# A change to a kernel

A Trainium2 kernel in Tile. Each change is traced through the code before it is run; then its result is given, and at the end why.

## The inputs

From the reference program:

~~~python
D_MODEL = 1024
BATCH = 1
SEQ = 1024
DEPTH = 2
GRID_W = 64
CTX_LEN = 256
N_EVEN = (DEPTH + 1) // 2
N_ODD = DEPTH // 2
NORM_EPS = 1e-6
CONV_WIDTH = D_MODEL // 2
CONV_TAPS = 3
RWKV_HEAD = 64
RWKV_HEADS = (D_MODEL // 2) // RWKV_HEAD
RWKV_WIDTH = RWKV_HEADS * RWKV_HEAD
DECAY_LORA = 64
ICLR_LORA = 64
RWKV_GN_EPS = 64e-5
A_COLS = 4 * CONV_WIDTH
RWKV_SHIFT_COLS = 3 * RWKV_WIDTH + DECAY_LORA + ICLR_LORA
RWKV_SPLITS = (RWKV_WIDTH, 2 * RWKV_WIDTH, 3 * RWKV_WIDTH, 3 * RWKV_WIDTH + DECAY_LORA)
EV_PROJ = A_COLS + RWKV_SHIFT_COLS + RWKV_WIDTH
EV_MIX = CONV_WIDTH + RWKV_WIDTH
MLA_HEADS = 8
QK_NOPE = 128
QK_ROPE = 64
V_HEAD = 128
Q_LORA = 384
KV_LORA = 256
MLA_WIDTH = MLA_HEADS * V_HEAD
Z_OFF = Q_LORA + KV_LORA + QK_ROPE
OD_PROJ = Z_OFF + MLA_WIDTH
SM_SCALE = (QK_NOPE + QK_ROPE) ** -0.5
ROPE_THETA = 10000.0
ROPE_PAIRS = QK_ROPE // 4
Q_BLOCK = 128
kernel_name = 'hybrid_conv_rwkv7_mla_prefix_dit'
_first_inputs = setup_inputs
~~~

The reference program's inputs, by name, type and shape:

~~~text
x: float32 [1, 1024, 1024]
c: float32 [1, 1024]
ctx: float32 [1, 256, 1024]
c_ctx: float32 [1024]
ada_w: float32 [2, 1024, 3072]
ada_b: float32 [2, 3072]
norm_w: float32 [2, 1024]
ev_w_in: float32 [1, 1024, 4224]
ev_conv_w: float32 [1, 3, 512]
ev_mu: float32 [1, 1664]
ev_k_k: float32 [1, 512]
ev_k_a: float32 [1, 512]
ev_w0: float32 [1, 2, 512]
ev_w2: float32 [1, 2, 64, 512]
ev_a0: float32 [1, 2, 512]
ev_a2: float32 [1, 2, 64, 512]
ev_r_k: float32 [1, 8, 64]
ev_lnx_w: float32 [1, 512]
ev_lnx_b: float32 [1, 512]
ev_w_out: float32 [1, 1024, 1024]
od_w_in: float32 [1, 1024, 1728]
od_q_a_norm: float32 [1, 384]
od_kv_a_norm: float32 [1, 256]
od_w_qb: float32 [1, 384, 1536]
od_w_kvb: float32 [1, 256, 2048]
od_gq_nope: float32 [1, 128]
od_gq_rope: float32 [1, 64]
od_gk_nope: float32 [1, 128]
od_gk_rope: float32 [1, 64]
od_w_o: float32 [1, 1024, 1024]
~~~

## The kernel

This version passes the check below. Parts that the changes do not touch are left out, as marked.

~~~python
import math
from contextlib import ExitStack
import numpy as np
import concourse.bass as bass
import concourse.tile as tile
from concourse import mybir
F32 = mybir.dt.float32
F32R = mybir.dt.float32r
I32 = mybir.dt.int32
AF = mybir.ActivationFunctionType
ALU = mybir.AluOpType
ET = mybir.EngineType
PSUM = bass.MemoryType.PSUM
DRAM = bass.MemoryType.DRAM
P = 128
D = 1024
KT = 8
NCTX = 256
NLAT = 1024
T = NCTX + NLAT
NT = T // P
C = 64
NCH = T // C
NCC = NCTX // C
# ... lines 25 to 41 left out
STEPS = (list(range(NCH)), list(range(NCC - 1, -1, -1)) + list(range(NCH - 1, NCC - 1, -1)))
def build(ctx, tc, I, out, dbg=None):
    nc = tc.nc
    V, S, G, TE, SY = nc.vector, nc.scalar, nc.gpsimd, nc.tensor, nc.sync
    dbg = dbg or {}
    def f(t):
        return t.bitcast(F32)
    def dump(name, t):
        if name in dbg:
            SY.dma_start(out=dbg[name], in_=f(t))
    dram = ctx.enter_context(tc.tile_pool(name="dram", bufs=1, space=DRAM))
    const = ctx.enter_context(tc.tile_pool(name="const", bufs=1))
    rkv_d = [dram.tile([P, 4, T], F32, name=f"rkv_d{j}") for j in range(4)]
    mix_d = [dram.tile([P, 4, T], F32, name=f"mix_d{i}") for i in range(2)]
    zb_d, bon_d = (dram.tile([P, 4, T], F32, name=n) for n in ("zb_d", "bon_d"))
    y_d = dram.tile([5, P, 4, 4, C], F32, name="y_d")
# ... lines 58 to 64 stand in the diff
    bt_d = [dram.tile([2, 2, NCH, 32, 32], F32, name=f"bt_d{j}") for j in range(4)]
    cst = const.tile([P, NCST], F32, name="cst")
    vec = const.tile([P, NVEC], F32, name="vec")
    cT = const.tile([P, KT, 2], F32, name="cT")
    SY.dma_start(out=cT, in_=I["cT"])
    SY.dma_start(out=cst, in_=I["cst"])
    SY.dma_start(out=vec, in_=I["vec"])
    def vc(name, i=0, n=1):
        s = _VEC[name][0] + i
        return vec[:, s:s + n]
    def cc(name):
        s, n = _CST[name]
        return cst[:, s:s + n]
    ident, bones, sel = cc("ident"), cc("bones"), cc("sel")
    mask = cc("mask")
    ones = const.tile([P, P], F32, name="ones")
# ... lines 81 to 84 left out
    S.activation(sc, cT, AF.Tanh, scale=0.5)
    V.tensor_scalar(sc, sc, 0.5, 0.5, op0=ALU.mult, op1=ALU.add)
    V.tensor_tensor(sc, sc, cT, op=ALU.mult)
# ... lines 88 to 103 left out
    def rsqrt_steps(pool, y, v, shape, tag):
        t = pool.tile(shape, F32, tag=tag + "_t", name=tag + "_t") if pool else tag
        V.tensor_scalar(y.bitcast(I32), v.bitcast(I32), 1, None, op0=ALU.logical_shift_right)
# ... lines 107 to 112 left out
    def split(H, L, x, eng=V):
        S.copy(H, x)
        eng.tensor_tensor(L, x, f(H), op=ALU.subtract)
    adas = [const.tile([P, 24, 2], F32, name=f"ada{l}") for l in range(2)]
    gsc = [const.tile([P, KT, 2], F32, name=f"gsc{l}") for l in range(2)]
    def ada(l, part, wpool, pspool, wt, pst, cw, wb=1, dma=SY, ahead=None, ep=None):
# ... lines 119 to 123 left out
        for n in range(0, D, cw):
# ... lines 125 to 127 left out
            for kt in range(KT):
                g = kt % 4
                TE.matmul(ps[32 * g:32 * g + 32, 0:cw], scp[:, kt, :], w[:, kt, :], start=kt < 4, stop=kt >= 4,
                          tile_position=(0, 32 * g))
# ... lines 132 to 136 left out
            for m in range(nm):
                TE.matmul(ps[:, m, :], ev[:, m * P:(m + 1) * P], sel, start=True, stop=True)
            c0 = part * 8 + n // P
            V.tensor_tensor(adas[l][:, c0:c0 + nm, :].rearrange("p m s -> p s m"), ps.rearrange("p m s -> p s m"),
                            vc("adab", l * 24 + c0, nm).unsqueeze(1).broadcast_to([P, 2, nm]), op=ALU.add)
            if part == 1:
                V.scalar_tensor_tensor(gsc[l][:, c0 - 8:c0 - 8 + nm].rearrange("p m s -> p s m"),
                                       adas[l][:, c0:c0 + nm].rearrange("p m s -> p s m"), 1.0,
                                       vc("norm", l * 8 + c0 - 8, nm).unsqueeze(1).broadcast_to([P, 2, nm]),
# ... lines 146 to 153 left out
    def rms_steps(pool, pspool, sq, w, n=D, st=None, b=None, dgs=4):
        nt = w // P
        rows = sq.shape[0]
        if st is None:
            st = pspool.tile([P, 8], F32, tag="rbc", name="rst")
        for i in range(nt):
            TE.matmul(st[:, i:i + 1], sq[:, i * P:(i + 1) * P], ones[0:rows, 0:1], start=True, stop=True)
# ... lines 161 to 165 left out
        V.tensor_tensor(dg, ident.unsqueeze(1).broadcast_to([P, nt, P]), y[:, :nt].unsqueeze(2).broadcast_to([P, nt, P]),
# ... lines 167 to 170 left out
        TE.matmul(b[:, :w], ones, dg.rearrange("p a b -> p (a b)"), start=True, stop=True)
# ... lines 172 to 174 left out
    def squares(pool, acc, x, first, eng):
        sq = pool.tile([P, 2, 256], F32, tag="sq", name="sq")
        S.activation(sq, x, AF.Square)
        if first:
            eng.tensor_tensor(acc, sq[:, 0], sq[:, 1], op=ALU.add)
        else:
            eng.tensor_tensor(sq[:, 0], sq[:, 0], sq[:, 1], op=ALU.add)
            eng.tensor_tensor(acc, acc, sq[:, 0], op=ALU.add)
    def finished(pool, pspool, l, H, L, xs, acc, n0):
# ... lines 184 to 186 left out
        for i, x in enumerate(xs):
            V.tensor_tensor(x, x, bc.unsqueeze(1).broadcast_to([P, 2, 256]), op=ALU.mult)
            for e in range(2):
                kt = 2 * i + e
                g, b = gsc[l][:, kt, s:s + 1], adas[l][:, kt, s:s + 1]
                if e:
                    S.activation(x[:, e], x[:, e], AF.Identity, scale=g, bias=b)
# ... lines 194 to 198 left out
    def weights(pool, src, shape, tag, bufs=1, raw=None, size=None, dma=SY, eng=V):
        n = shape[1] * shape[2]
        w = pool.tile([P, size or n], F32, tag=raw or tag + "r", name=tag + "r", bufs=bufs)
        w = w[:, :n].rearrange("p (a b) -> p a b", a=shape[1])
        dma.dma_start(out=w, in_=src)
        def parts():
            wh = pool.tile(shape, F32R, tag=tag + "h", name=tag + "h")
            wl = pool.tile(shape, F32R, tag=tag + "l", name=tag + "l")
            split(wh, wl, w, eng)
            return wh, wl
        return parts
    def gemm3(ps, WH, WL, XH, XL, n):
        q = 0
        for kt in range(n):
            for w, x in ((WH, XH), (WH, XL), (WL, XH)):
                TE.matmul(ps, w(kt), x(kt), start=q == 0, stop=q == 3 * n - 1)
                q += 1
    hs = (slice(0, 64), slice(64, 128))
    pe = const.tile([P, 2, NCH, 4], F32, name="pe")
    ch0 = ExitStack()
    hp = ch0.enter_context(tc.tile_pool(name="h0", bufs=1, side="left"))
    H = hp.tile([P, KT, T], F32R, name="h0H")
    L = hp.tile([P, KT, T], F32R, name="h0L")
    c0 = ExitStack()
    pp = c0.enter_context(tc.tile_pool(name="pad", bufs=1, side="left"))
    ep = c0.enter_context(tc.tile_pool(name="e0p", bufs=1, side="left"))
    wp = c0.enter_context(tc.tile_pool(name="w0p", bufs=2, side="left"))
    pps = c0.enter_context(tc.tile_pool(name="p0ps", bufs=2, space=PSUM))
    psd = c0.enter_context(tc.tile_pool(name="d0ps", bufs=1, space=PSUM))
    order = [12, 4, 0, 8, 5, 1, 9, 13, 17, 18, 19, 20, 6, 2, 10, 14, 7, 3, 11, 21, 22, 23, 24, 15, 25, 26, 27, 28, 16, 29, 30, 31, 32]
    raw, cur = [], []
    def fetch(dma=S):
        if order:
            raw.append(weights(wp, I["w_in"][order.pop(0)], [P, KT, P], "w", dma=dma))
    def fetched():
        if raw:
            cur.append(raw.pop(0)())
    pads = []
    for i in range(2):
        t = pp.tile([P, T + 3], F32, name=f"pad{i}")
        pads.append(t)
# ... lines 240 to 247 left out
    psb = c0.enter_context(tc.tile_pool(name="prps", bufs=2, space=PSUM))
    psa = c0.enter_context(tc.tile_pool(name="psA", bufs=2, space=PSUM))
    psm = c0.enter_context(tc.tile_pool(name="psM", bufs=1, space=PSUM))
    with ExitStack() as c2:
        x2 = c2.enter_context(tc.tile_pool(name="x0b", bufs=2, side="right"))
        wad = c2.enter_context(tc.tile_pool(name="x0w", bufs=1, side="right"))
        c2.enter_context(tc.manual_schedule(engines={ET.PE, ET.DVE, ET.Pool}))
        xs = []
        for n0 in range(0, T, 256):
            x = x2.tile([P, KT, 256], F32, tag="x", name="x", bufs=5)
            SY.dma_start(out=x, in_=I["xT"][:, :, n0:n0 + 256])
            xs.append([x[:, i:i + 2] for i in range(0, KT, 2)])
# ... lines 260 to 264 left out
        for i in range(4):
            for e in range(2):
                ws[e].append(wad.tile([P, KT, 256], F32, tag="adaw", name="adaw", bufs=4))
# ... lines 268 to 274 left out
        for n, x in enumerate(xs):
            acc = accs[:, 2 * (n % 2):2 * (n % 2) + 2]
            sqs = []
            for i, t in enumerate(x):
                sqs.append(pads[i % 2][:, i // 2 * 512:i // 2 * 512 + 512].rearrange("p (a b) -> p a b", a=2))
# ... lines 280 to 283 left out
            for i in range(2):
                TE.matmul(st[:, 2 * n + i:2 * n + i + 1], acc[:, 0, i * P:(i + 1) * P], ones[:, 0:1], start=True, stop=True)
# ... lines 286 to 290 left out
        for n, t in enumerate(bank3):
            w = 4 if n < 2 else 2
            dg = pads[n % 2][:, n // 2 * 512:n // 2 * 512 + w * P].rearrange("p (a b) -> p a b", b=P)
            V.tensor_tensor(dg, ident.unsqueeze(1).broadcast_to([P, w, P]),
                            y[:, 4 * n:4 * n + w].unsqueeze(2).broadcast_to([P, w, P]), op=ALU.mult)
            TE.matmul(t[:, 0:w * P], ones, dg.rearrange("p a b -> p (a b)"), start=True, stop=True)
# ... lines 297 to 302 left out
        first = [[pps.tile([P, 512], F32, tag="p", name="p"), pps.tile([P, 512], F32, tag="p", name="p"),
# ... lines 304 to 306 left out
        def product(x, i, g):
            (wh, wl), ps, (n0, n1) = firsts[x], first[x][g], GROUPS[g]
            for kt in (2 * i, 2 * i + 1):
                for e, (w, h) in enumerate(((wh, H), (wh, L), (wl, H))):
                    TE.matmul(ps[:, :n1 - n0], w[:, kt, :], h[:, kt, n0:n1], start=kt + e == 0, stop=kt + e == 9)
        for i in range(4):
            rest = []
            for n, x in enumerate(xs):
# ... lines 315 to 317 left out
                for e in range(2):
# ... lines 319 to 321 left out
                    if n in MDA:
                        S.activation(h[:, e], t, AF.Identity, bias=b)
                        rest.append((V.scalar_tensor_tensor, (lo[:, e], t, b, f(h[:, e])), dict(op0=ALU.add, op1=ALU.subtract)))
                    else:
                        S.activation(t, t, AF.Identity, bias=b)
# ... lines 327 to 334 left out
                if i == 0 and n == SPLIT:
                    fetched()
                    firsts.append(cur.pop())
# ... lines 338 to 353 left out
    def pad_pieces(n0, n1):
        r = []
        for a, b, o in ((n0, min(n1, NCTX), 1), (max(n0, NCTX), n1, 2)):
            if a < b:
                r.append((a + o, a - n0, b - a))
        return r
    more = steps(*(ada(l, part, wp, psd, "ar", "d", P, dma=S) for l, part in ((0, 2), (1, 1), (1, 0), (1, 2))))
    def project(m):
        if first:
            if len(first) == 1:
                fetch()
            for ps, (n0, n1) in zip(first.pop(0), GROUPS):
# ... lines 366 to 368 left out
        for x, (n0, n1) in enumerate(GROUPS):
            ps = pps.tile([P, 512], F32, tag="p", name="p")
            for kt in range(KT):
                for e, (w, h) in enumerate(((wh, H), (wh, L), (wl, H))):
                    TE.matmul(ps[:, :n1 - n0], w[:, kt, :], h[:, kt, n0:n1], start=kt + e == 0, stop=kt + e == KT + 1)
# ... lines 374 to 406 left out
                n0, n1, ps = part
                for a, o, w in pad_pieces(n0, n1):
                    V.tensor_tensor(g[:, a - 1:a - 1 + w], ps[:, o:o + w], g[:, a - 1:a - 1 + w], op=ALU.mult)
            yield
        for part in project(20 + j * 4):
            if part:
                n0, n1, ps = part
                z = silu_ps(ps, n1 - n0)
                for a, o, w in pad_pieces(n0, n1):
                    V.scalar_tensor_tensor(z[:, o:o + w], z[:, o:o + w], 0.5, g[:, a - 1:a - 1 + w], op0=ALU.mult, op1=ALU.mult)
                (G if j == 3 else SY).dma_start(out=mix_d[0][:, j, n0:n1], in_=z)
            yield
    def zb(j):
        for part in project(13 + j):
            if part:
# ... lines 422 to 431 stand in the diff
        scanm = cc("scan")
        NB, N = 4, 256
        wl = lp.tile([P, T], F32R, name="wl")
        al = lp.tile([P, T], F32R, name="al")
        w2h, w2l = (lp.tile([P, 2, 2, P], F32R, name=n) for n in ("w2h", "w2l"))
        G.tensor_copy(w2l[64:128].rearrange("p a b c -> p (a b c)"), dv[64:128, 56:57].broadcast_to([64, 4 * P]))
        w2s = []
        Es = [bp.tile([P, NB, C + 1], F32, name=f"E{i}") for i in range(2)]
        for i in range(2):
            G.memset(Es[i][:, :, 0:1], 1.0)
        ready, done, turn = set(), [0] * 4, [0]
        def spare():
            turn[0] += 1
            if turn[0] % 2:
                return psm.tile([P, 512], F32, tag="m", name="m")
            return psd.tile([P, 512], F32, tag="d", name="m")
        LAG = 4
        def shifted(i):
# ... lines 450 to 476 left out
            if e == 1:
# ... lines 478 to 481 left out
                for n0, n1 in GROUPS:
# ... lines 483 to 485 left out
                    TE.matmul(ps[:, :n1 - n0], bones, sq[:, n0:n1], start=True, stop=True)
# ... lines 487 to 491 left out
            if e == 2:
                vt = ep.tile([P, T + 1], F32, tag="eb", name="vt")[:, 0:T].rearrange("p (m i) -> p m i", i=P)
                for m0 in range(0, NT, 4):
                    n = min(4, NT - m0)
                    ps = spare().rearrange("p (a b) -> p a b", b=P)
                    for m in range(n):
                        TE.transpose(ps[:, m, :], o[:, (m0 + m) * P:(m0 + m + 1) * P], ident)
# ... lines 499 to 501 left out
                for b in range(2):
                    for h in range(2):
                        SY.dma_start(out=v_d.rearrange("c p j w -> p c j w")[hs[h], b::2, j, :], in_=vt[hs[b], :, hs[h]])
# ... lines 505 to 512 left out
        cs = ExitStack()
# ... lines 514 to 516 left out
        def load_x(j, q):
            xs.append(bp.tile([P, 4, N], F32, tag="x", name="x", bufs=2))
            SY.dma_start(out=xs[-1], in_=rkv_d[j][:, :, q * N:q * N + N])
        def load_w2(j):
            w = lp.tile([P, 2, P], F32, tag="w2", name="w2")
            for e in range(2):
                SY.dma_start(out=w[hs[e]], in_=I["wa2"][e][:, :, j * P:(j + 1) * P])
            w2s.append(w)
        def split_w2():
            w = w2s.pop()
            for e in range(2):
                for h in range(2):
                    S.copy(w2h[hs[h], e], w[hs[e]])
                V.tensor_tensor(w2l[0:64, e], w[hs[e]], f(w2h[hs[e], e]), op=ALU.subtract)
        def unit(j, q):
            n0, c0 = q * N, q * NB
            bks, BKs, ARs = {}, {}, {}
            def decays(d):
# ... lines 535 to 539 left out
                for e, w in enumerate((wl, al)):
                    TE.matmul(ps[:, e], w2h[:, e, d, :], w[:, n0:n0 + N], start=True, stop=False)
                    TE.matmul(ps[:, e], w2l[:, e, d, :], w[:, n0:n0 + N], start=False, stop=True)
# ... lines 543 to 547 left out
                bk = bp.tile([P, NB, 2, C], F32, tag="bk", name="bk", bufs=2)
                S.activation(bk[:, :, 0], c3(t2), AF.Copy, bias=-0.5, scale=-0.5)
                S.activation(rev(bk[:, :, 1]), c3(t2), AF.Identity, bias=omhka[:, j:j + 1], scale=hka[:, j:j + 1])
                S.activation(E[:, :, 1:C + 1], c3(t1), AF.Exp, scale=-0.5 * KAPPA)
                S.activation(t1, t1, AF.Exp, scale=0.5 * KAPPA)
                S.copy(pe[:, d, c0:c0 + NB, j], E[:, :, C])
                bks[d] = bk, t1
            def operands(d):
# ... lines 556 to 561 left out
                AR = bp.tile([P, NB, 2, C], F32, tag="AR", name="AR", bufs=2)
                V.tensor_tensor(AR[:, :, 0], a, E[:, :, 0:C], op=ALU.mult)
                V.tensor_tensor(AR[:, :, 1], r, rev(E[:, :, 1:C + 1]), op=ALU.mult)
                V.tensor_tensor(bk[:, :, 0], bk[:, :, 0], a, op=ALU.mult)
                V.tensor_tensor(bk[:, :, 1], bk[:, :, 1], c3(x[:, 2]), op=ALU.mult)
                BK = bp.tile([P, NB, 2, C], F32, tag="BK", name="BK", bufs=2)
# ... lines 568 to 570 left out
                else:
                    V.tensor_tensor(BK, bk, c3(t1).unsqueeze(2).broadcast_to([P, NB, 2, C]), op=ALU.mult)
                BKs[d], ARs[d] = BK, AR
                if d:
                    kds = x[:, 2]
                    V.tensor_tensor(c3(kds), bks[0][0][:, :, 1], bks[1][0][:, :, 1], op=ALU.add)
                    V.scalar_tensor_tensor(kds, kds, vc("r_k", j), x[:, 1], op0=ALU.mult, op1=ALU.mult)
            def chunks(d):
                BK, AR = BKs[d], ARs[d]
                M = bp.tile([P, NB, 2, 3, C], F32, tag="M", name="M", bufs=2)
                pa = [psa.tile([P, NB, 2, C], F32, tag="A", name="A") for _ in range(2)]
                for c in range(NB):
                    for h in range(2):
                        TE.matmul(pa[h][:, c], BK[hs[h], c], AR[hs[h], c], start=True, stop=True, tile_position=(64 * h, 0))
                for h in range(2):
                    V.tensor_tensor(M[:, :, h, ::2], pa[h], mask[:, d * P:(d + 1) * P].rearrange("p (x w) -> p x w", x=2)
                                    .unsqueeze(1).broadcast_to([P, NB, 2, C]), op=ALU.mult)
                ps = psb.tile([P, NB, P], F32, tag="b", name="b")
# ... lines 589 to 601 stand in the diff
                TE.matmul(ps[:, :N], bones, x[:, 2], start=True, stop=True)
                V.tensor_tensor(x[:, 3], x[:, 3], ps[:, :N], op=ALU.mult)
                for h in range(2):
                    SY.dma_start(out=bon_d[hs[j % 2], j // 2 * 2 + h, n0:n0 + N], in_=x[hs[h], 3])
            return decays, operands, chunks, bonus
        def merge(j):
            turn[0] += 1
            if j == 3 and turn[0] % 2:
                t = psa.tile([P, 2, 2 * P], F32, tag="A", name="m").rearrange("p a b -> p (a b)")
            elif turn[0] % 2:
                t = psm.tile([P, 512], F32, tag="m", name="m")
            else:
                t = psb.tile([P, 512], F32, tag="b", name="m")
            return t[:, 0:320].rearrange("p (u t) -> p u t", t=32)
        def invert(j):
            eng = G if j < 3 else SY
            BL = vp.tile([4 * NCH, 2, 32, 32], F32, tag="vA", name="BL")
            for d in range(2):
                for h in range(2):
                    for b in range(2):
                        p0, r0 = (2 * d + h) * NCH, b * 32
                        eng.dma_start(out=BL[p0:p0 + NCH, b], in_=g2_d[d][:, h, r0:r0 + 32, j, r0:r0 + 32])
            tm = vp.tile([4 * NCH, 32 * 32], F32, tag="vB", name="tm")
            yield
            for q in range(1, 31):
# ... lines 627 to 629 left out
                V.tensor_tensor(tv, BL[:, :, q:q + 1, q + 1:32].broadcast_to([4 * NCH, 2, q, m]),
                                BL[:, :, 0:q, q:q + 1].broadcast_to([4 * NCH, 2, q, m]), op=ALU.mult)
# ... lines 632 to 635 left out
            BT = vp.tile([4 * NCH, 32, 32], F32, tag="vB", name="BT")
            V.tensor_copy(BT, BL[:, 0].rearrange("p s t -> p t s"))
            eng.dma_start(out=bi_d[j].rearrange("d h u b s t -> (d h u) b s t"), in_=BL)
            eng.dma_start(out=bt_d[j].rearrange("d h u s t -> (d h u) s t"), in_=BT)
# ... lines 640 to 642 left out
            def blocks(d):
                W = vp.tile([P, NCH, C], F32, tag=("vA", "vB")[d], name="W")
                if d and j == 3:
                    X, NQ = (vp2.tile([P, NCH, 32], F32, name=n) for n in ("X", "NQ"))
                else:
                    X, NQ = (vp.tile([P, NCH, 32], F32, tag=t, name=t) for t in ("X", "NQ"))
                for h, (rl, rh) in enumerate(rows):
                    eng.dma_start(out=NQ[rl], in_=g2_d[d][:, h, 0:32, j, 32:64].rearrange("u s t -> s u t"))
                    eng.dma_start(out=X[rl], in_=bt_d[j][d, h].rearrange("u s t -> s u t"))
                    for b, rb in enumerate((rl, rh)):
                        eng.dma_start(out=W[rb, :, b * 32:b * 32 + 32], in_=bi_d[j][d, h, :, b].rearrange("u s t -> s u t"))
                    G.memset(W[rh, :, 0:32], 0.0)
                return W, X, NQ
            ahead = [blocks(d) for d in range(2)] if j == 3 else []
            for d in range(2):
                W, X, NQ = ahead[d] if ahead else blocks(d)
                for _ in range((6, 3)[d] if j < 3 else PAUSE[d]):
                    yield
                for i, us in enumerate(halves):
                    ps = merge(j)
                    for rl, rh in rows:
                        for u in range(10):
                            TE.matmul(ps[rh, u, :], NQ[rl, us.start + u, :], X[rl, us.start + u, :], start=True, stop=True,
                                      tile_position=(rl.start, rh.start))
                    for rl, rh in rows:
                        S.copy(NQ[rh, us], ps[rh])
                    if i or j < 3:
                        yield
                for i, us in enumerate(halves):
                    ps = merge(j)
                    for rl, rh in rows:
                        for u in range(10):
                            TE.matmul(ps[rl, u, :], NQ[rh, us.start + u, :], W[rh, us.start + u, 32:64], start=True, stop=True,
                                      tile_position=(rh.start, rl.start))
                    for rl, rh in rows:
# ... lines 678 to 684 stand in the diff
            for job, tail in jobs:
                for n, _ in enumerate(job):
                    next(after, None)
                    yield
                    if tail and n == tail:
                        break
                yield from after
                if tail:
                    after = job
            yield from after
        def shifts(j):
            return [(shifted(i), 4) for i in (4 + j, j, 8 + j)]
        chain = overlapped([(shifted(12), 2)] + shifts(0) + shifts(1) + [(zb(0), 0), (conv(0), 0)] + shifts(2)
                           + [(zb(1), 0)] + shifts(3)
                           + [(t, 0) for t in (conv(1), zb(2), conv(2), zb(3), conv(3))])
        uo = [(j, q) for j in range(4) for q in range(5)]
        us = [unit(*u) for u in uo] + [None]
        inv = iter(())
        owed = paced = 0.0
        def step(rate):
# ... lines 705 to 708 left out
            for i in range(max(k, m)):
                advance(chain, i < k)
                advance(inv, i < m)
# ... lines 712 to 724 left out
        for n, (j, q) in enumerate(uo):
# ... lines 726 to 748 left out
            if q == 4:
                advance(inv, 99)
                inv = invert(j)
        cm.close()
        cb.close()
        vp2 = c1.enter_context(tc.tile_pool(name="inv2", bufs=1, side="right"))
        cs.enter_context(tc.manual_schedule(engines=INVM))
        owed = 0.0
        for n, _ in enumerate(inv):
# ... lines 758 to 762 left out
    c0.close()
    ch0.close()
    cw = ExitStack()
    wop = cw.enter_context(tc.tile_pool(name="wo", bufs=1, side="left"))
    def normalise(pool, y, eng, fine=False):
# ... lines 768 to 773 left out
        V.scalar_tensor_tensor(y3, m[:, 0].unsqueeze(2).broadcast_to([P, 16, C]), -1.0 / C, y3, op0=ALU.mult, op1=ALU.add)
# ... lines 775 to 780 left out
            if fine and i == 1:
                yield
        eng.tensor_tensor(y3, y3, m[:, 2].unsqueeze(2).broadcast_to([P, 16, C]), op=ALU.mult)
        yield o.rearrange("p (s h t) -> p s h t", s=2, h=2)
    def outputs(pool, q, bufs):
        n = slice(q * 256, q * 256 + 256)
        r = []
        for j in (0, 2):
            for src in (bon_d, zb_d):
                r.append(pool.tile([P, 2, 256], F32, tag="gn", name="gn", bufs=bufs))
                SY.dma_start(out=r[-1], in_=src[:, j:j + 2, n])
        return r
    def gated(pspool, y, j, o, bn, zt):
        ps = pspool.tile([P, 4, 2, C], F32, tag="g", name="g")
        for c in range(4):
# ... lines 796 to 802 stand in the diff
        V.scalar_tensor_tensor(zt, zt, 0.5, o, op0=ALU.mult, op1=ALU.mult)
    LATE = (1, 2, 3, 4)
    mq0 = cw.enter_context(tc.tile_pool(name="mq0", bufs=1, side="left"))
    mixes = {}
    def mix_load(pool, tag, e, q, j, bufs=2):
        w = pool.tile([P, 2, 256], F32, tag=tag, name=tag, bufs=bufs)
        SY.dma_start(out=w, in_=mix_d[e][:, j:j + 2, q * 256:q * 256 + 256])
        return w
    WH = [wop.tile([P, KT, P], F32R, name=f"woH{m}") for m in range(8)]
# ... lines 812 to 832 stand in the diff
        def split_out():
            parts = [(m, e) for m in range(8) for e in (slice(0, 4), slice(4, 8))]
            ws = []
            for i, (m, e) in enumerate(parts):
                for x, y in parts[i + len(ws):i + WRB]:
                    ws.append(gp.tile([P, 4, P], F32, tag="wr", name="wr", bufs=WRB))
                    SY.dma_start(out=ws[-1], in_=I["w_out"][x][:, y])
                if not i:
                    yield
                split(WH[m][:, e], WL[m][:, e], ws.pop(0))
                yield
        def early(q):
            r = outputs(gp, q, 4)
            for o in normalise(gp, ys[q], G, True):
                yield
            for x in range(2):
                yield from gated(psG, ys[q], 2 * x, o[:, x], *r[2 * x:2 * x + 2])
                G.dma_start(out=mix_d[1][:, 2 * x:2 * x + 2, q * 256:q * 256 + 256], in_=r[2 * x + 1])
                if x:
                    yield
        def ahead():
            mixes[0, 0] = [mq0.tile([P, 4, 256], F32R, tag=t, name=t) for t in ("mh", "ml")]
            ws = [mix_load(gp, "gn", 0, 0, j, 4) for j in (0, 2)]
            yield
            for j, w in zip((0, 2), ws):
                split(*(t[:, j:j + 2] for t in mixes[0, 0]), w)
                yield
        heads = [(j, h) for j in range(4) for h in range(2)]
        seen = {}
        side = split_out()
# ... lines 863 to 907 stand in the diff
                ys[q] = ys[0]
            yc = ys[q][:, c % 4]
            if c in seen:
                V.tensor_tensor(yc, yps[d], yc, op=ALU.add)
            else:
                S.copy(yc, yps[d])
            seen[c] = seen.get(c, 0) + 1
            if all(seen.get(4 * q + i) == 2 for i in range(4)):
                if q in LATE:
# ... lines 917 to 924 stand in the diff
                    load(d, n + NBUF - 1)
# ... lines 926 to 941 stand in the diff
    ops = ch1.enter_context(tc.tile_pool(name="wops", bufs=4, space=PSUM))
    gps = ch1.enter_context(tc.tile_pool(name="gnps", bufs=2, space=PSUM))
    H = hp.tile([P, KT, T], F32R, name="h1H")
    L = hp.tile([P, KT, T], F32R, name="h1L")
    early = {}
    EARLY, LAST = ((0, NCTX), (NCTX, 768)), (2, 3)
    def products1(wh, wl, n0, n1, pool=ops, tag="o"):
        ps = pool.tile([P, 512], F32, tag=tag, name="p")
        gemm3(ps[:, :n1 - n0], lambda kt: wh[:, kt, :], lambda kt: wl[:, kt, :],
              lambda kt: H[:, kt, n0:n1], lambda kt: L[:, kt, n0:n1], KT)
        return ps
    OUTM = {ET.PE}
    with ExitStack() as c1:
        mp = c1.enter_context(tc.tile_pool(name="mx", bufs=1, side="left"))
        mq = c1.enter_context(tc.tile_pool(name="mq", bufs=2, side="left"))
        gp = c1.enter_context(tc.tile_pool(name="mr", bufs=2, side="left"))
        aps = c1.enter_context(tc.tile_pool(name="adaps", bufs=2, space=PSUM))
        c1.enter_context(tc.manual_schedule(engines=OUTM))
        def mixed(x):
# ... lines 961 to 966 left out
            if (q, 0) not in mixes:
                put(0, [mix_load(gp, "gn", 0, q, j, GB) for j in (0, 2)])
            if q in LATE:
                y = gp.tile([P, 4, 4, C], F32, tag="gy", name="gy", bufs=1)
                SY.dma_start(out=y, in_=y_d[q])
                r = outputs(gp, q, GB)
# ... lines 973 to 983 left out
            else:
                ws = [mix_load(gp, "gn", 1, q, j, GB) for j in (0, 2)]
            put(1, ws)
            yield
        GB, XB, GE = 3, 6, (V, V)
# ... lines 989 to 991 left out
        after = iter(())
        advance(mixed(0), 99)
        for x, q in enumerate(quarters):
# ... lines 995 to 1000 left out
            for e in range(2):
                MH, ML = mixes[q, e]
                for m in range(8):
                    advance(after, AFTER.count(8 * e + m))
                    advance(nxt, NEXT[x].count(8 * e + m))
                    for kt in range(4):
                        for i, (w, y) in enumerate(((WH, MH), (WH, ML), (WL, MH))):
                            TE.matmul(ps[m // 2][:, m % 2], w[m][:, 4 * e + kt, :], y[:, kt, :],
                                      start=e + m % 2 + kt + i == 0, stop=e + m % 2 + kt + i == 7)
                    if e and m % 2:
                        xr = mp.tile([P, 2, 256], F32, tag="xr", name="xr", bufs=XB)
                        xs.append(xr)
# ... lines 1013 to 1018 left out
                    if x == 4 and e and m in (2, 4, 6):
                        for i in range(2):
                            c = slice(4 * i, 4 * i + 4)
                            w = gp.tile([P, 4, P], F32, tag="gn", name="wr", bufs=GB)
# ... lines 1023 to 1032 left out
    cw.close()
    dump("h1H", H)
    dump("h1L", L)
    if dbg.get("stop") == 2:
        if "x1" in dbg:
            SY.dma_start(out=dbg["x1"], in_=x1_d)
        ch1.close()
# ... lines 1040 to 1046 left out
    krp = ctx.enter_context(ExitStack()).enter_context(tc.tile_pool(name="kr", bufs=1, side="left"))
    kr1 = krp.tile([P, T], F32R, name="kr1")
    kr2 = krp.tile([P, T], F32R, name="kr2")
    clat = ExitStack()
    lat = clat.enter_context(tc.tile_pool(name="lat", bufs=1, side="left"))
# ... lines 1052 to 1057 left out
    with ExitStack() as c1:
        cp = ExitStack()
        p1 = cp.enter_context(tc.tile_pool(name="p1", bufs=1, side="left"))
        p2 = c1.enter_context(tc.tile_pool(name="p1b", bufs=2, side="right"))
        rps = c1.enter_context(tc.tile_pool(name="p1rp", bufs=2, space=PSUM))
        c1.enter_context(tc.manual_schedule(engines={ET.PE}))
# ... lines 1064 to 1072 left out
        def next_weights(n, s):
            for _ in range(n):
                if todo:
                    m = todo.pop(0)
                    loaded.append((m, weights(p2, I["od_in"][m], [P, KT, P], "w1", 2)))
# ... lines 1078 to 1081 left out
        def normalised(raw, acc, n, gains, dH, dL, n0, n1):
# ... lines 1083 to 1086 left out
            V.tensor_tensor(raw[:, 0:n, n0:n1], raw[:, 0:n, n0:n1], bc.unsqueeze(1).broadcast_to([P, n, w]), op=ALU.mult)
# ... lines 1088 to 1139 left out
        SY.dma_start(out=gcs, in_=I["rope"])
        grope = p1.tile([P, 2, 64], F32, name="grope")
        SY.dma_start(out=grope, in_=I["gqr"].broadcast_to([P, 2, 64]))
        for e in range(2):
            G.tensor_tensor(gcs[:, :, e, :], gcs[:, :, e, :], grope[:, e, :].unsqueeze(1).broadcast_to([P, 8, 64]), op=ALU.mult)
        G.tensor_copy(kr2[64:128, :], dv[64:128, 56:57].broadcast_to([64, T]))
        takes = {}
        for x, (m, (n0, n1)) in enumerate(units):
# ... lines 1148 to 1151 left out
            if (m, n0) == (AWT, NCTX):
                cp.close()
                rw = clat.enter_context(tc.tile_pool(name="a_w", bufs=1, side="left"))
# ... lines 1155 to 1168 left out
            if job:
                jobs.insert(0 if m == 5 else len(jobs), job)
    ch1.close()
    co = ExitStack()
    with ExitStack() as c1:
        kp = c1.enter_context(tc.tile_pool(name="a_kv", bufs=2, side="right"))
        qp = c1.enter_context(tc.tile_pool(name="a_q", bufs=5, side="right"))
        sp = c1.enter_context(tc.tile_pool(name="a_s", bufs=2, side="right"))
        cw = ExitStack()
        rp = cw.enter_context(tc.tile_pool(name="a_k", bufs=1, side="left"))
        rq = cw.enter_context(tc.tile_pool(name="a_r", bufs=1, side="left"))
        psS = c1.enter_context(tc.tile_pool(name="a_psS", bufs=1, space=PSUM))
        psT = c1.enter_context(tc.tile_pool(name="a_psT", bufs=2, space=PSUM))
        psO = c1.enter_context(tc.tile_pool(name="a_psO", bufs=1, space=PSUM))
# ... lines 1183 to 1187 left out
        def kprep(h):
# ... lines 1189 to 1209 left out
            for i in range(0, NT, 4):
                x, r = (a[:, i:min(i + 4, NT)] for a in (raw, rr))
                (V if i == 0 else G).tensor_tensor(x, x, r.unsqueeze(2).broadcast_to(list(x.shape)), op=ALU.mult)
            yield
            for i in range(0, NT, 4):
                n = min(4, NT - i)
                ps = psT.tile([P, 512], F32, tag="t", name="pk")
                for q in range(n):
                    TE.transpose(ps[:, q * P:(q + 1) * P], raw[:, i + q, :], ident)
# ... lines 1219 to 1222 left out
        def qprep(g, q0):
# ... lines 1224 to 1242 left out
            for a, w, e in ((256, 64, 2), (0, P, 0)):
                x = raw[:, :, a:a + 2 * w].rearrange("p i (h c) -> p i h c", h=2)
                (V if g == 0 else G).tensor_tensor(x, x, rr[:, :, e:e + 2].unsqueeze(3).broadcast_to([P, 4, 2, w]), op=ALU.mult)
# ... lines 1246 to 1257 left out
            for h in range(2):
                ps = psT.tile([P, 512], F32, tag="t", name="pq")
                for i in range(4):
                    TE.transpose(ps[:, i * P:(i + 1) * P], raw[:, i, h * P:(h + 1) * P], ident)
# ... lines 1262 to 1266 left out
            for i in range(4):
                TE.transpose(ps[:, i * P:(i + 1) * P], raw[:, i, 256:384], ident)
            for h in range(2):
                t = qt[2 * g + h, q0]
                S.copy(t[0:64, 2], ps[hs[h]])
                V.tensor_tensor(t[64:128, 2], ps[hs[h]], f(t[0:64, 2]), op=ALU.subtract)
# ... lines 1273 to 1275 left out
        def scores(h, n, i, b):
# ... lines 1277 to 1281 left out
            for e, (x, y) in enumerate(((q[:, 0, qs], kH), (q[:, 0, qs], kL), (q[:, 1, qs], kH),
                                        (q[:, 2, qs], kr1), (q[:, 2, qs], kr2))):
                TE.matmul(s, x, y[:, n0:n1], start=e == 0, stop=e == 4)
            if b == 1:
                mxs[i] = sp.tile([P, 10], F32, tag="mx", name="mx", bufs=4)
            V.tensor_reduce(mxs[i][:, b:b + 1], s, axis=mybir.AxisListType.X, op=ALU.max)
        def exps(h, n, i):
# ... lines 1289 to 1291 left out
            pt = sp.tile([P, T], F32, tag="p", name="p", bufs=4)
# ... lines 1293 to 1301 left out
        def transposed(h, n, k):
            ps = psT.tile([P, 2, 256], F32, tag="t", name="pT")
            for e in range(2):
                for i in range(2):
                    TE.transpose(ps[:, e, i * P:(i + 1) * P], pts[h, n, i][:, (2 * k + e) * P:(2 * k + e + 1) * P], ident)
            pH = sp.tile([P, 2, 256], F32R, tag="pH", name="pH", bufs=3)
            pL = sp.tile([P, 2, 256], F32R, tag="pL", name="pL", bufs=3)
            split(pH, pL, ps)
            pHL[k] = pH, pL
        def values(h, n, k):
            vH, vL = kv[h][2:4]
            o = po[:, n % 2, :]
            pH, pL = pHL[k]
            for e in range(2):
                for q_, (a, b) in enumerate(((vH, pH), (vH, pL), (vL, pH))):
                    TE.matmul(o, a[:, 2 * k + e, :], b[:, e, :], start=k + e + q_ == 0, stop=k + e + q_ == 7)
            if k == 4:
                oz = zts[h][:, n * 256:(n + 1) * 256]
                V.scalar_tensor_tensor(oz, oz, 0.5, o, op0=ALU.mult, op1=ALU.mult)
                if h < 7:
                    SY.dma_start(out=oz_d[h, :, n * 256:(n + 1) * 256], in_=oz)
                else:
                    c = slice(n * 256, n * 256 + 256)
                    split(OH[7][:, c], OL[7][:, c], oz)
        def load_z(h):
            zts[h] = sp.tile([P, NLAT], F32, tag="zt", name="zt", bufs=1)
# ... lines 1328 to 1332 left out
        c1.enter_context(tc.manual_schedule(engines=ATTM))
# ... lines 1334 to 1352 left out
        for x, (h, n) in enumerate(groups):
# ... lines 1354 to 1357 left out
            if (h, n) == (7, 0):
                cw.close()
                clat.close()
                op = co.enter_context(tc.tile_pool(name="o_p", bufs=2, side="left"))
# ... lines 1362 to 1365 left out
            for step in ORDER:
# ... lines 1367 to 1370 left out
                elif kind == "v":
                    values(h, n, *args)
# ... lines 1373 to 1388 left out
    with ExitStack() as c1:
        o2 = c1.enter_context(tc.tile_pool(name="o_q", bufs=3, side="right"))
        ops = c1.enter_context(tc.tile_pool(name="o_ps", bufs=4, space=PSUM))
# ... lines 1392 to 1404 left out
    co.close()
def _tables():
# ... lines 1407 to 1418 left out
    row = np.repeat(np.arange(NLAT // 64, dtype=f), 64)
    col = np.tile(np.arange(64, dtype=f), NLAT // 64)
    inv = f(10000.0) ** (-np.arange(16, dtype=f) / f(16))
    ang = np.stack([row[:, None] * inv, col[:, None] * inv], 1)
# ... lines 1423 to 1427 left out
def layout(I):
    I = {k: np.asarray(v) for k, v in I.items()}
    def ch(v):
        return v.reshape(-1, P).T
    def halves(v):
        return v.reshape(v.shape[:-1] + (2, 2, 16)).swapaxes(-3, -2).reshape(v.shape)
# ... lines 1434 to 1436 left out
    def rw(v, axis):
        v = np.moveaxis(v, axis, 0)
        v = v.reshape((2, 2, 2, 64) + v.shape[1:]).swapaxes(1, 2).reshape(v.shape)
# ... lines 1440 to 1442 left out
    X = np.concatenate([I["ctx"][0], I["x"][0]], 0)
# ... lines 1444 to 1452 left out
    def blocks(w, cols):
        k = w.shape[0] // P
# ... lines 1455 to 1458 left out
    W = I["ev_w_in"][0]
    W = np.concatenate([W[:, :3712], rw(W[:, 3712:4224], 1)], 1)
    R["w_in"] = blocks(W, order)
    R["wa2"] = np.stack([I["ev_w2"][0].transpose(1, 0, 2), I["ev_a2"][0].transpose(1, 0, 2)])
    W = I["ev_w_out"][0]
    R["w_out"] = blocks(np.concatenate([W[:512], rw(W[512:], 0)], 0), range(0, D, P))
    W = I["od_w_in"][0]
    W = np.concatenate([W[:, :640], pair(W[:, 640:704]), W[:, 704:]], 1)
    R["od_in"] = blocks(W, range(0, 1792, P))
# ... lines 1468 to 1473 left out
def kernel(**inputs):
# ... lines 1475 to 1478 left out
    for name, a in layout(inputs).items():
        arrays[f"in_{name}_dram"] = a
        aps[name] = nc.dram_tensor(f"in_{name}_dram", a.shape, mybir.dt.from_np(a.dtype), kind="ExternalInput").ap()
    out = nc.dram_tensor("out_0_dram", (KT, P, NLAT), F32, kind="ExternalOutput").ap()
    with tile.TileContext(nc) as tc, ExitStack() as ctx:
# ... lines 1484 to 1487 left out
~~~

## The check

Each version is built for the chip and then run in the instruction-level simulator with its race detector on. The run must end, and the outputs must be finite and agree with the reference within bounds. A version can fail by a data race, a semaphore race, a deadlock, NaN or inf, wrong values, a read of memory that it has not written, or a refusal by the build. The simulator fills memory that was never written with NaN and refuses most reads of bytes that still belong to an earlier tile. Tile gives a tile its slot at its first write; tiles of one tag take their slots in the order in which the code first writes them, while other ready work may be reordered; a deadlock over slots is found when the kernel is built. The race detector takes semaphore waits and drains, with what follows from them, as order. Queue order serves between TensorE's matmuls and transposes, except in the row-tile case below; on another engine it does not order a compute instruction's write after an earlier compute instruction's read, whatever the distance. It also counts as data races, when nothing orders them, two engines on one PSUM bank and 32-partition quadrant, reads included; two matmuls from different row tiles of one tiling mode into one bank and quadrant; and two Pool instructions in which different Q7 cores both read or both write the same 16 partitions, the cores being counted from each operand's start partition. A wait on an engine's compute instruction covers its earlier compute instructions. Most reads of SBUF or PSUM bytes last written under another tensor's name are refused, padding included.

## Change 1, to the kernel above

~~~diff
--- before.py
+++ after.py
@@ -58,7 +58,9 @@
     x1_d = dram.tile([8, P, T], F32, name="x1_d")
     z1_d = dram.tile([8, P, NLAT], F32, name="z1_d")
     oz_d = dram.tile([8, P, NLAT], F32, name="oz_d")
-    xk_d = [dram.tile([NCH, P, 4, 8 * C], F32, name=f"xk_d{d}") for d in range(2)]
+    xa_d = [dram.tile([NCH, P, 4, 2 * C], F32, name=f"xa_d{d}") for d in range(2)]
+    xv_d = [dram.tile([NCH, P, 4, 3 * C], F32, name=f"xv_d{d}") for d in range(2)]
+    xb_d = [dram.tile([NCH, P, 11 * C], F32, name=f"xb_d{d}") for d in range(2)]
     g2_d = [dram.tile([NCH, 2, 64, 4, C], F32, name=f"g2_d{d}") for d in range(2)]
     v_d = dram.tile([NCH, P, 4, C], F32, name="v_d")
     bi_d = [dram.tile([2, 2, NCH, 2, 32, 32], F32, name=f"bi_d{j}") for j in range(4)]
@@ -422,10 +424,12 @@
                 n0, n1, ps = part
                 SY.dma_start(out=zb_d[:, j, n0:n1], in_=silu_ps(ps, n1 - n0))
             yield
+    cv = ExitStack()
+    vp = cv.enter_context(tc.tile_pool(name="inv", bufs=1, side="right"))
+    last_w = []
     with ExitStack() as c1:
         cm = c1.enter_context(ExitStack())
         cm.enter_context(tc.manual_schedule(engines={ET.PE}))
-        vp = c1.enter_context(tc.tile_pool(name="inv", bufs=1, side="right"))
         lp = c1.enter_context(tc.tile_pool(name="lora", bufs=1, side="right"))
         cb = c1.enter_context(ExitStack())
         bp = cb.enter_context(tc.tile_pool(name="prep", bufs=1, side="right"))
@@ -589,13 +593,14 @@
                 for c in range(NB):
                     TE.transpose(ps[:, c, :], BK[:, c], ident)
                 S.copy(M[:, :, :, 1], ps.rearrange("p c (h w) -> p c h w", h=2))
-                xk = xk_d[d][c0:c0 + NB].rearrange("c p j w -> p c j w")[:, :, j, :]
-                SY.dma_start(out=xk[:, :, 0:2 * C], in_=AR.rearrange("p c x w -> p c (x w)"))
+                xa, xv, xb = (t[d][c0:c0 + NB].rearrange(r) for t, r in
+                              ((xa_d, "c p j w -> p c j w"), (xv_d, "c p j w -> p c j w"), (xb_d, "c p w -> p c w")))
+                SY.dma_start(out=xa[:, :, j], in_=AR.rearrange("p c x w -> p c (x w)"))
                 for h in range(2):
                     SY.dma_start(out=g2_d[d][c0:c0 + NB, h].rearrange("c p j w -> p c j w")[:, :, j, :], in_=M[0:64, :, h, 0])
                 for h in range(2):
-                    SY.dma_start(out=xk[hs[h], :, 2 * C:5 * C], in_=M[64:128, :, h].rearrange("p c x w -> p c (x w)"))
-                    SY.dma_start(out=xk[hs[h], :, 6 * C:8 * C], in_=M[0:64, :, h, 1:3].rearrange("p c x w -> p c (x w)"))
+                    SY.dma_start(out=xv[hs[h], :, j], in_=M[64:128, :, h].rearrange("p c x w -> p c (x w)"))
+                    SY.dma_start(out=xb[hs[1 - h], :, j * 2 * C:(j + 1) * 2 * C], in_=M[0:64, :, h, 1:3].rearrange("p c x w -> p c (x w)"))
             def bonus():
                 x = xs.pop(0)
                 ps = psb.tile([P, 512], F32, tag="b", name="b")
@@ -678,7 +683,10 @@
                         S.copy(W[rl, us, 32:64], ps[rl])
                     if j < 3:
                         yield
-                eng.dma_start(out=xk_d[d].rearrange("c p j w -> p c j w")[:, :, j, 5 * C:6 * C], in_=W)
+                if j < 3:
+                    eng.dma_start(out=xb_d[d].rearrange("c p w -> p c w")[:, :, (8 + j) * C:(9 + j) * C], in_=W)
+                else:
+                    last_w.append(W)
                 yield
         def overlapped(jobs):
             after = iter(())
@@ -796,7 +804,7 @@
             TE.transpose(ps[:, c].rearrange("p h t -> p (h t)"), y[:, c, j:j + 2].rearrange("p j i -> p (j i)"), ident)
         yield
         for h in range(2):
-            S.activation(o[:, h].rearrange("p (c t) -> p c t", t=C), ps[:, :, h], AF.Identity,
+            S.activation(o[:, h].rearrange("p (c t) -> p c t", t=C), ps[:, :, 1 - h], AF.Identity,
                          scale=vc("lnw", j + h), bias=vc("lnb", j + h))
         G.tensor_tensor(o, o, bn, op=ALU.add)
         yield
@@ -812,21 +820,21 @@
     WL = [wop.tile([P, KT, P], F32R, name=f"woL{m}") for m in range(8)]
     with ExitStack() as c1:
         c1.enter_context(tc.manual_schedule(engines={ET.PE, ET.DVE, ET.Activation}))
-        yp = c1.enter_context(tc.tile_pool(name="rw_y", bufs=1, side="right"))
-        gp = c1.enter_context(tc.tile_pool(name="gn", bufs=1, side="right"))
-        op = c1.enter_context(tc.tile_pool(name="rw_scan0", bufs=1, side="right"))
-        sp = c1.enter_context(tc.tile_pool(name="rw_scan", bufs=1, side="right"))
+        op = c1.enter_context(tc.tile_pool(name="rw_scan0", bufs=1, side="right", reuse_waits="tile"))
+        yp = c1.enter_context(tc.tile_pool(name="rw_y", bufs=1, side="right", reuse_waits="tile"))
+        gp = c1.enter_context(tc.tile_pool(name="gn", bufs=1, side="right", reuse_waits="tile"))
+        sp = c1.enter_context(tc.tile_pool(name="rw_scan", bufs=1, side="right", reuse_waits="tile"))
         psZ = c1.enter_context(tc.tile_pool(name="rw_psZ", bufs=1, space=PSUM))
         psG = c1.enter_context(tc.tile_pool(name="rw_psG", bufs=1, space=PSUM))
         NBUF, WRB = 3, 5
         ys = {q: yp.tile([P, 4, 4, C], F32, name=f"y{q}") for q in (3, 0, 4, 1)}
-        XK, VT = {}, {}
+        XA, XV, XB, VT = {}, {}, {}, {}
         def load(d, n):
             c = STEPS[d][n]
-            XK[d, n] = op.tile([P, 4, 8 * C], F32, tag=f"XK{d}", name=f"XK{d}", bufs=NBUF)
-            SY.dma_start(out=XK[d, n], in_=xk_d[d][c])
-            VT[d, n] = sp.tile([P, 4, C], F32, tag=f"VT{d}", name=f"VT{d}", bufs=NBUF)
-            SY.dma_start(out=VT[d, n], in_=v_d[c])
+            for x, src, shape, tag in ((VT, v_d, [P, 4, C], "VT"), (XV, xv_d[d], [P, 4, 3 * C], "XV"),
+                                       (XA, xa_d[d], [P, 4, 2 * C], "XA"), (XB, xb_d[d], [P, 11 * C], "XB")):
+                x[d, n] = op.tile(shape, F32, tag=f"{tag}{d}", name=f"{tag}{d}", bufs=NBUF)
+                SY.dma_start(out=x[d, n], in_=src[c])
         for n in range(NBUF - 1):
             for d in range(2):
                 load(d, n)
@@ -863,45 +871,50 @@
         state, Z, U = [None, None], [None, None], [None, None]
         zp, sps, yps = ([psZ.tile([P, 4, C], F32, name=f"{t}{d}") for d in range(2)] for t in "zsy")
         up = psZ.tile([P, 2, 4, C], F32, name="u")
-        A_, R_, AK_, K_, ARK_, W_, B_, ARB_ = range(8)
-        def products(out, d, n, x, y, first=False, last=False):
-            w = XK[d, n]
-            for j, h in heads:
-                TE.matmul(out[hs[h], j], w[hs[h], j, x * C:(x + 1) * C], y[hs[h], j], start=first and j == 0, stop=last and j == 3,
-                          tile_position=(64 * h, 64 * h))
+        def products(*sets):
+            for j in range(4):
+                for out, block, y, ri, ci, first, last in sets:
+                    for h in range(2):
+                        r, c = hs[h ^ ri], hs[h ^ ci]
+                        TE.matmul(out[c, j], block(j)[r], y[r, j], start=first and j == 0, stop=last and j == 3,
+                                  tile_position=(r.start, c.start))
+        def block(t, i):
+            return lambda j: t[:, j, i * C:(i + 1) * C]
         def values(d, n):
-            products(zp[d], d, n, AK_, VT[d, n], True, n == 0)
-            if n + 1 < NCH:
-                products(sps[d], d, n, K_, VT[d, n], True)
+            v, w = VT[d, n], XV[d, n]
+            products((zp[d], block(w, 0), v, 0, 0, True, n == 0), (yps[d], block(w, 2), v, 0, 1, True, False))
         def z_part(d, n):
             if n:
-                products(zp[d], d, n, A_, state[d], False, True)
+                w = XA[d, n]
+                products((zp[d], block(w, 0), state[d], 0, 0, False, True), (yps[d], block(w, 1), state[d], 0, 1, False, False))
             Z[d] = sp.tile([P, 4, C], F32, tag=f"Z{d}", name=f"Z{d}", bufs=2)
             S.copy(Z[d], zp[d])
         def u_part(d, n):
-            products(up[:, d], d, n, W_, Z[d], True, True)
+            w, c = XB[d, n], STEPS[d][n]
+            inv = lambda j: w[:, (8 + j) * C:(9 + j) * C] if j < 3 else last_w[d][:, c]
+            sets = [(up[:, d], inv, Z[d], 0, 1, True, True)]
+            if n + 1 < NCH:
+                sets.append((sps[d], block(XV[d, n], 1), VT[d, n], 0, 0, True, False))
+            products(*sets)
             U[d] = sp.tile([P, 4, C], F32, tag=f"U{d}", name=f"U{d}", bufs=2)
             S.copy(U[d], up[:, d])
-        def y_part(d, n):
-            products(yps[d], d, n, ARK_, VT[d, n], True)
-            if n:
-                products(yps[d], d, n, R_, state[d])
         def s_part(d, n):
-            if n + 1 == NCH:
-                return
-            products(sps[d], d, n, B_, U[d], False, True)
-            new = sp.tile([P, 4, C], F32, tag=f"S{d}", name=f"S{d}", bufs=2)
-            pb = pe[:, d, STEPS[d][n]].unsqueeze(2).broadcast_to([P, 4, C])
-            if n:
-                t = sp.tile([P, 4, C], F32, tag=f"t{d}", name=f"t{d}")
-                V.tensor_tensor(t, sps[d], state[d], op=ALU.add)
-                V.tensor_tensor(new, t, pb, op=ALU.mult)
-            else:
-                V.tensor_tensor(new, sps[d], pb, op=ALU.mult)
-            state[d] = new
-        def y_end(d, n):
             nonlocal side
-            products(yps[d], d, n, ARB_, U[d], False, True)
+            w = XB[d, n][:, 0:8 * C].rearrange("p (j w) -> p j w", j=4)
+            sets = [(yps[d], block(w, 1), U[d], 1, 1, False, True)]
+            if n + 1 < NCH:
+                sets.insert(0, (sps[d], block(w, 0), U[d], 1, 0, False, True))
+            products(*sets)
+            if n + 1 < NCH:
+                new = sp.tile([P, 4, C], F32, tag=f"S{d}", name=f"S{d}", bufs=2)
+                pb = pe[:, d, STEPS[d][n]].unsqueeze(2).broadcast_to([P, 4, C])
+                if n:
+                    t = sp.tile([P, 4, C], F32, tag=f"t{d}", name=f"t{d}")
+                    V.tensor_tensor(t, sps[d], state[d], op=ALU.add)
+                    V.tensor_tensor(new, t, pb, op=ALU.mult)
+                else:
+                    V.tensor_tensor(new, sps[d], pb, op=ALU.mult)
+                state[d] = new
             c = STEPS[d][n]
             q = c // 4
             if q not in ys:
@@ -917,8 +930,7 @@
                     G.dma_start(out=y_d[q], in_=ys[q])
                 else:
                     side = steps(early(q), side, ahead())
-        for d in range(2):
-            values(d, 0)
+        values(0, 0)
         for n in range(NCH):
             for d in range(2):
                 if n + NBUF <= NCH:
@@ -926,16 +938,15 @@
                 e, m = 1 - d, n - 1 + d
                 z_part(d, n)
                 if m >= 0:
-                    y_end(e, m)
-                    if m + 1 < NCH:
-                        values(e, m + 1)
-                u_part(d, n)
-                y_part(d, n)
+                    s_part(e, m)
                 if d or n != 1:
                     advance(side, 1)
-                s_part(d, n)
-        y_end(1, NCH - 1)
+                u_part(d, n)
+                if m + 1 < NCH:
+                    values(e, m + 1)
+        s_part(1, NCH - 1)
         advance(side, 99)
+    cv.close()
     cs.close()
     ch1 = ExitStack()
     hp = ch1.enter_context(tc.tile_pool(name="h1", bufs=1, side="right"))
~~~

### Trace

1. Hunks in order.
- DRAM: `xk_d` becomes `xa_d` [NCH,P,4,128], `xv_d` [NCH,P,4,192], `xb_d` [NCH,P,704].
- Pool `vp` moves to its own stack `cv`; new list `last_w`.
- `chunks`: AR to `xa`, `M[64:128]` to `xv[hs[h]]`, `M[0:64,:,h,1:3]` to `xb[hs[1-h]]`.
- `invert`: W goes to `xb_d` columns (8+j)·64 for j<3; for j=3 it stays in SBUF.
- `gated`: reads `ps[:, :, 1 - h]`.
- Scan pools are reordered with `reuse_waits="tile"`; tags VT, XV, XA, XB, 3 buffers each, in `op`.
- `products` takes sets with row and column halves swapped by `ri`, `ci`; targets are `zp`, `sps`, `yps`, `up`.
- The loop is reordered; `cv.close()` is added.

2. DRAM coverage. `xb` columns j·128..(j+1)·128, j=0..3, fill 0..511, both partition halves through h=0,1. W fills 512..703 for j=0..2, and 11·64 = 704. `xa` and `xv` are written for every j, chunk group and half. Each load reads only written bytes. `last_w` gets d=0 and then d=1 during `invert(3)`; `last_w[d][:, c]` is [P,64], and `vp` stays open until `cv.close()`. No allocation of tags vA/vB after these two W tiles is printed, so their slots stay theirs.

3. Block mapping. The old order was A,R,AK,K,ARK,W,B,ARB. XA blocks 0,1 are A,R. XV blocks 0,1,2 are AK,K,ARK. XB per j holds B then ARB. In `values`, zp takes block 0 and yps block 2. In `z_part`, zp takes A and yps takes R. In `u_part`, sps takes K. In `s_part`, sps takes B and yps takes ARB. All eight match.

4. Halves. With `ri=0, ci=1`, `up` for head h lands in `hs[1-h]`, so U is swapped. `xb[hs[1-h]]` holds head h's B and ARB, matching `ri=1`. The sps set has `ci=0`: rows `hs[1-h]`, output `hs[h]`, the layout of `state`. All three yps sets write `hs[1-h]` for head h. So y has swapped partition halves; after the transpose these are the free index, and `ps[:, :, 1 - h]` swaps them back. The middle of `normalise` and lines before `gated`'s transpose are partly left out; the printed part works per group of 64 columns.

5. Loop order and state. Sequence: values(0,0); z(0,0), u(0,0), values(1,0); z(1,0), s(0,0), u(1,0), values(0,1); z(0,1), s(1,0), u(0,1), values(1,1); and so on. Per direction the order is values, z, u, s. `z_part(0,1)` reads `state[0]` set by s(0,0), which is the state entering chunk 1, as in the old `y_part`. In the last trip, n=19, d=0: s(1,18), values(1,19). With d=1: s(0,19), no values since m+1=20. The final `s_part(1,19)` follows. Every step is covered once.

6. Accumulation flags. `start` is set at j=0 for both h, and the two h outputs sit in different partition halves. The Trainium skill page "PSUM — Partial Sum Buffer" states that a first matmul clears the bits of the bank only on the quadrants it writes, so j=1..3 overwrite and later sets accumulate. `up[:,0]` and `up[:,1]` share a bank, but each group is complete within one `u_part`. At n=0, yps gets ARK then ARB; zp stops in `values`. Values are consistent.

7. Slots. `load(d, n+2)` runs at the top of (n,d) and needs the slot of (d, n−1). For d=0, XB[0,n−1] was last read in s(0,n−1), issued at (n−1, d=1). For d=1, XB[1,n−1] was last read in s(1,n−1), issued at (n, d=0). XV, VT and XA are released earlier. With `n + NBUF <= NCH`, n=17 loads step 19, the last. No cycle forms. PSUM: 6 tiles plus `up` plus `psG` make 8 banks, unchanged.

8. SBUF. Per direction per buffer: VT 1024 B, XV 3072, XA 2048, XB 2816, total 8960 against 8192+1024 = 9216. This saves 6·256 = 1536 B. `vp` stays live instead: vA 8192, vB 5120, X and NQ 2560 each, about 18 KiB more during the scan. The total cannot be formed because tiles of other pools are left out. `cs` closes after `cv`. `reuse_waits` is not described here.

9. Row tiles into one bank × quadrant. The same PSUM page states that writes from different row tiles of one tiling mode into one bank × quadrant collide, and the check does not accept TensorE queue order for them. In the old code every matmul was at `(64h, 64h)`, so each output half had one row tile. Each target now:
- zp: always `ri=ci=0`, so half h comes from row tile 64h only.
- up: always (0,1), one row tile per half.
- sps: K uses (0,0), so half `hs[h]` is written from row tile 64h; B uses (1,0), so the same half is written from row tile 64(1−h). Two row tiles meet.
- yps: ARK and R use (0,1), so half `hs[1-h]` is written from row 64h; ARB uses (1,1), so it is written from row 64(1−h). Two row tiles meet.

10. Is the yps pair ordered? s(d,n) reads `U[d]`, written by `S.copy(U[d], up[:, d])`, which waits for the last `up` matmul, j=3, h=1, of `u_part(d,n)`. A wait on an engine's compute instruction covers its earlier compute instructions. The ARK and R matmuls precede `u_part`, so the wait covers them. The next `values` overwrites yps after the evacuation into `yc`, which waits on the ARB writes. This pair is ordered.

11. Is the sps pair ordered? In `u_part` the sets are `[up, sps]`, so for each j the order is up h0, up h1, sps h0, sps h1. At j=3 the last `up` matmul precedes `sps[d][hs[0],3]` at (0,0) and `sps[d][hs[1],3]` at (64,64). The copy into U[d] depends on `up` only, so its wait need not cover these two.
Between u(0,0) and s(0,0), TensorE issues values(1,0), and z(1,0), which has no matmul at n=0. s(0,0) then writes `sps[0][hs[0],0]` from row tile 64, tile position (64,0), into the bank and quadrants 0–1 that K's j=3 matmul wrote from row tile 0.
Its operand waits are on U[0] and on the XB DMA. `S.copy(Z[1], zp[1])` comes after the U[0] copy on ScalarE and waits for values(1,0), which would cover the K matmuls. But the first TensorE instruction that waits on Z[1] is in u(1,0), after s(0,0). So the wait on U[0] reaches the ScalarE tick of that copy only, and through it only `up` j=3.
In middle trips, z(1,n) waits on `state[1]` from VectorE, produced by s(1,n−1), which precedes u(0,n). That does not cover it either. `advance(side, 1)` comes after `s_part`. No printed line orders the pair.

12. Weighing. Layouts, flags, coverage and slots close. The space growth of step 8 and the new pool argument are unresolved, and a build refusal would come first, but no printed line shows one. Step 11 leaves the two j=3 K matmuls of `u_part` unordered against the B matmuls of `s_part` from the other row tile, in the same bank and quadrants of `sps[d]`, first at s(0,0). The chain closes only if the copy's wait falls on a later matmul than `up` needs, which the printed lines do not show. The forecast is a data race of the PSUM row-tile kind.

Verdict before the run: it fails with a data race (chance of passing: 42 in 100).

### Result

The version failed with a data race.

~~~text
PsumBankConflict: PSUM bank conflict (core 0): PE WRITE(s0_7676) and the earlier PE WRITE(s0_7676) both use PSUM bank 2, partitions 0-31, and nothing orders them: the earlier instruction is PE instruction #4140 and engine PE is only synchronized with PE instructions through #4139. PSUM collision: two Tensor Engine matmuls from different row tiles (stationary operands at SBUF partitions 0 and 64, tiling mode 64x64) write the same PSUM bank quadrant (partitions 0-63 and 0-63) without ordering. The PE array runs different row tiles of one tiling mode concurrently; on trn2 this is NRT error 1004 (PSUM_COLLISION) at 4 or more fp32 columns per matmul and silently wrong sums at 1-2 columns.
Prior Instruction I-7731 :  PE Matmult out=[dt.float32@s0_7676_set+192:[[256, 64], [1, 64]]] in=[dt.float32@VT0_7642_set+192:[[256, 64], [1, 64]], dt.float32@XV0_7644_set+640:[[768, 64], [1, 64]]] start_tensor_calc=False stop_tensor_calc=False tile_size=(64, 64) tile_position=(0, 0) 
Current Instruction I-7761 :  PE Matmult wait:S[Activation_49]>=728 out=[dt.float32@s0_7676_set:[[256, 64], [1, 64]]] in=[dt.float32@U0_7733_set+16384:[[256, 64], [1, 64]], dt.float32@XB0_7648_set+45056:[[704, 64], [1, 64]]] start_tensor_calc=False stop_tensor_calc=False tile_size=(64, 64) tile_position=(64, 0) 
~~~

## Trying a fix

Step 11 of the trace: PE #4140 (I-7731, `s0` +192, row tile 0) is K at j=3, h=0; the wait `Activation_49` of I-7761 (B, row tile 64) reaches only #4139, the last `up` matmul. Appending the `sps` set after `up` leaves K outside; it must come first.

~~~diff
--- before.py
+++ after.py
@@ -895,5 +895,5 @@
             sets = [(up[:, d], inv, Z[d], 0, 1, True, True)]
             if n + 1 < NCH:
-                sets.append((sps[d], block(XV[d, n], 1), VT[d, n], 0, 0, True, False))
+                sets.insert(0, (sps[d], block(XV[d, n], 1), VT[d, n], 0, 0, True, False))
             products(*sets)
             U[d] = sp.tile([P, 4, C], F32, tag=f"U{d}", name=f"U{d}", bufs=2)
~~~

With `sps` first, each j issues K for both heads before `up`, so the `up` matmul at j=3, h=1 is last. The copy into `U[d]` waits for it, and B waits for that copy, which covers every K matmul. Operands, flags, tiles and space stay as they were; `yps` was already ordered. What remains is a fault that the first one hid, such as wrong values from left-out lines. Chance of passing: 87 in 100.

The patched version passed the check.

The pass confirms that K ahead of the last `up` matmul closes the conflict, and that no second fault that the check can find was hidden; the patched version was not run on a chip. It cures the fault. It gives up an overlap: the copy into `U[d]` now waits for the j=3 K matmuls too. "leaves K outside" holds only for the two K matmuls at j=3: those at j=0 to 2 already preceded the last `up` matmul. "it must come first" is too strong: K could also go into `values`, which precedes `u_part`.

## Why change 1 failed

The rule: matmuls from different row tiles of one tiling mode that write one PSUM bank and quadrant need synchronisation, and queue order does not serve. It comes from the check and from the Trainium skill page "PSUM — Partial Sum Buffer". The first kernel was protected by `tile_position=(64 * h, 64 * h)`, one row tile per half.

On a chip an overlap at 64 columns gives error 1004; whether it occurs across 17 intervening matmuls is not run.

The trace in hindsight. Step 11 decided it, building on step 9. One detail of step 11 is false: it gives the B matmul a wait on the XB DMA too, but I-7761 carries only the ScalarE wait, since `u_part(0,0)` had already read `XB[0, 0]` through `inv`. Its conclusion stands.

The first result settles step 12's doubt about where the copy's wait falls. It also settles step 8: the kernel built, so the space and `reuse_waits` raised no refusal.

The pass bears out step 10: in the patched version each half of `yps` is still written from two row tiles, and the wait on `U[d]` orders them. It also bears out step 4, which rested partly on left-out lines, since the values agree with the reference.

To carry over. When a change alters the tile positions, the PSUM outputs or the order of tiled matmuls, list for each PSUM bank and quadrant the row tiles that write it. Where two meet, find the exact matmul on which the intervening wait falls, since interleaved sets can leave later matmuls uncovered.
